# A change to a kernel

A Trainium2 kernel in raw Bass. Each change is traced through the code before it is run; then its result is given, and at the end why.

## The inputs

From the reference program:

~~~python
D_MODEL = 1024
BATCH = 1
SEQ = 512
DEPTH = 1
DEC_BATCH = 8
DEC_SEQ = 16
PAST_LEN = 512
CHUNK = 64
MIX_WIDTH = D_MODEL
HEAD_DIM = 64
ATT_WIDTH = D_MODEL // 2
ATT_HEADS = ATT_WIDTH // HEAD_DIM
CONV_CH = MIX_WIDTH - ATT_WIDTH
CONV_WIDTH = 31
IN_COLS = 3 * ATT_WIDTH + 2 * CONV_CH
Q_BLOCK = 128
PEER_HEADS = 8
PEER_KEY_DIM = 256
PEER_HALF = PEER_KEY_DIM // 2
N_KEYS = 128
N_EXPERTS = N_KEYS * N_KEYS
PEER_TOPK = 16
PEER_TOKEN_BLOCK = 256
EPS = 1e-6
kernel_name = "hybrid_stickbreak_conformer_peer_stream_step"
_drawn_inputs = setup_inputs
def setup_inputs(seed: int = 0) -> dict:
    key = jax.random.key(seed)
    ks = jax.random.split(key, 20)
    f32 = jnp.float32
    nrm = lambda k, shape, s: jax.random.normal(k, shape, f32) * s
    return {
        "x_prompt": nrm(ks[0], (BATCH, SEQ, D_MODEL), 1.0),
        "x_sample": nrm(ks[1], (DEC_BATCH, DEC_SEQ, D_MODEL), 1.0),
        "cache_k": nrm(ks[2], (DEPTH, DEC_BATCH, ATT_HEADS, PAST_LEN, HEAD_DIM), 1.0),
        "cache_v": nrm(ks[3], (DEPTH, DEC_BATCH, ATT_HEADS, PAST_LEN, HEAD_DIM), 1.0),
        "state_conv": nrm(ks[4], (DEPTH, DEC_BATCH, CONV_WIDTH - 1, CONV_CH), 0.5),
        "norm1_g": 1.0 + nrm(ks[5], (DEPTH, D_MODEL), 0.02),
        "w_in": nrm(ks[6], (DEPTH, D_MODEL, IN_COLS), D_MODEL ** -0.5),
        "q_norm_g": 1.0 + nrm(ks[7], (DEPTH, HEAD_DIM), 0.02),
        "k_norm_g": 1.0 + nrm(ks[8], (DEPTH, HEAD_DIM), 0.02),
        "conv_w": nrm(ks[9], (DEPTH, CONV_WIDTH, CONV_CH), CONV_WIDTH ** -0.5),
        "conv_b": nrm(ks[10], (DEPTH, CONV_CH), 0.01),
        "conv_ln_g": 1.0 + nrm(ks[11], (DEPTH, CONV_CH), 0.02),
        "conv_ln_b": nrm(ks[12], (DEPTH, CONV_CH), 0.01),
        "w_out": nrm(ks[13], (DEPTH, MIX_WIDTH, D_MODEL), MIX_WIDTH ** -0.5),
        "norm2_g": 1.0 + nrm(ks[14], (DEPTH, D_MODEL), 0.02),
        "peer_wq": nrm(ks[15], (DEPTH, D_MODEL, PEER_HEADS * PEER_KEY_DIM), D_MODEL ** -0.5),
        "peer_keys": nrm(ks[16], (DEPTH, 2, N_KEYS, PEER_HALF), PEER_HALF ** -0.5),
        "peer_u": nrm(ks[17], (DEPTH, N_EXPERTS, D_MODEL), D_MODEL ** -0.5),
        "peer_v": nrm(ks[18], (DEPTH, N_EXPERTS, D_MODEL), 0.5),
    }
def setup_inputs(seed=0):
    import zlib
    import numpy as np
    out = dict(_drawn_inputs(seed))
    spreads = {}
    factors = {'q_norm_g': 10.691,
     'k_norm_g': 8.655,
     'conv_b': 2.738,
     'conv_ln_b': 11.359,
     'conv_ln_g': 2.724,
     'norm2_g': 2.699}
    for name, (base, spread) in spreads.items():
        noise = np.random.default_rng([zlib.crc32(name.encode()), seed]).standard_normal(out[name].shape)
        drawn = base * np.exp(spread * noise) if base else spread * noise
        out[name] = __import__('jax').numpy.asarray(drawn.astype(out[name].dtype))
    for name, factor in factors.items():
        out[name] = (out[name] * factor).astype(out[name].dtype)
    return out
~~~

## The kernel

This version passes the check below. Parts that the changes do not touch are left out, as marked.

~~~python
from contextlib import ExitStack
import concourse.bass as bass
from concourse import mybir
F32 = mybir.dt.float32
BF16 = mybir.dt.bfloat16
U32 = mybir.dt.uint32
ALU = mybir.AluOpType
ACT = mybir.ActivationFunctionType
AX_X = mybir.AxisListType.X
P = 128
D = 1024
DC = D // P
SEQ = 512
DEC_B, DEC_T = 8, 16
PAST = 512
HEADS, HD = 8, 64
AW = HEADS * HD
CC = AW // P
# ... lines 19 to 21 left out
KR = PAST // P
# ... lines 23 to 30 left out
NT = 1 + SEQ // P
PASSES = [[0, 1], [2, 3, 4]]
TMAX = max(len(t) for t in PASSES) * P
GATE, CONVA, KEY, VAL, QRY = 4, 3, 1, 2, 0
BLOCKS = (GATE, CONVA, KEY, VAL, QRY)
TURNED = (CONVA, KEY, QRY)
# ... lines 37 to 42 stand in the diff
    for p, tiles in enumerate(PASSES):
        n0 = p * WPP
        if p == 0:
            items += [("wload", 0), ("wload", 1)]
        items += [("norm", p, u) for u in tiles] + [("fence", "norm", p)]
        body = []
        for j, blk in enumerate(BLOCKS):
            body += [("proj", p, blk, u) for u in tiles]
# ... lines 51 to 64 stand in the diff
        out, done = [], 0
        for i, it in enumerate(body):
            out.append(it)
# ... lines 68 to 91 left out
    for it, cost in zip(items[start:], costs):
# ... lines 93 to 120 left out
    for it in items:
        if it[0] not in ("dots", "add", "ycopy"):
# ... lines 123 to 129 left out
def trunk(nc, x_prompt, x_sample, cache_k, cache_v, state_conv, norm1_g, w_in, q_norm_g, k_norm_g,
# ... lines 131 to 135 left out
    for it in items:
# ... lines 137 to 144 left out
        return sum(1 for it in of[:upto] if it[2] in blocks)
    ctx = ExitStack()
    with ctx:
        def sb(name, shape, dt=F32):
            return ctx.enter_context(nc.sbuf_tensor(name, shape, dt))
        def sem(name):
            return ctx.enter_context(nc.semaphore(name))
# ... lines 152 to 154 left out
        kT = sb("kT", [P, CC, NT * P])
        v_sb = sb("v_sb", [P, NT, AW])
        q_or_top = sb("q_or_top", [P, CC * TMAX])
        hT = sb("hT", [P, DC, TMAX])
        mixT = sb("mixT", [P, DC, TMAX])
        wbuf = sb("wbuf", [P, 2, DC, 512])
        convP = sb("convP", [P, CC, HIST + SEQ])
        work = sb("work", [P, 4096])
        g2_bc = sb("g2_bc", [P, D])
        diag = sb("diag", [P, 2, GRP, P])
        ident = sb("ident", [P, P])
        neg_ident = sb("neg_ident", [P, P])
        neg_from = sb("neg_from", [P, P])
        neg_after = sb("neg_after", [P, P])
        neg_ones = sb("neg_ones", [P, P])
        mean_ones = sb("mean_ones", [P, P])
        ident_b = sb("ident_b", [P, P], BF16)
        masks = sb("masks", [P, 2 * P], BF16)
        keysT = sb("keysT", [P, 2, NKEY])
        NPR = DC + 3 * CC + 1
        par = sb("par", [P, NPR])
# ... lines 176 to 191 left out
        qT = q_or_top[:, :].rearrange("p (c t) -> p c t", c=CC)
# ... lines 193 to 195 left out
        uflat = u_rows[:, :, :, :].rearrange("p a g d -> p (a g d)")
        vflat = v_rows[:, :, :, :].rearrange("p a g d -> p (a g d)")
        vc = vflat.rearrange("p (s b h r d) -> p s b h r d", s=2, b=DEC_B, h=2, r=KR)
# ... lines 199 to 204 stand in the diff
        key_rows = uflat[:, o + 1664:o + 1920].rearrange("p (a d) -> p a d", a=2)
        kc = tok_rows[:, :, :].rearrange("p a d -> p (a d)").rearrange(
            "p (b r h d) -> p b r h d", b=DEC_B, h=2, r=KR)
        xs = work[:, 0:2 * D].rearrange("p (a d) -> p a d", a=2)
        h2s = work[:, 2 * D:4 * D].rearrange("p (a d) -> p a d", a=2)
        sig = work[:, 0:1536].rearrange("p (a d) -> p a d", a=3)
        raw = work[:, 1536:2560].rearrange("p (a d) -> p a d", a=2)
        sqr = work[:, 2560:3072]
        tsrc = work[:, 3072:4096].rearrange("p (a d) -> p a d", a=2)
# ... lines 214 to 219 stand in the diff
        rest = work[:, 2 * TMAX:2 * TMAX + 3 * P].rearrange("p (a t) -> p a t", a=3)
        cand = work[:, 0:2048].rearrange("p (h c) -> p h c", h=PH)
        eq = work[:, 2048:4096].rearrange("p (j a) -> p j a", a=PK)
# ... lines 223 to 233 left out
        ps = ctx.enter_context(nc.psum_tensor("ps", [P, 4096], F32))
        def bank(b, n=1):
            return ps[:, 512 * b:512 * (b + n)]
# ... lines 237 to 246 left out
        setup_tr = sem("setup_tr")
# ... lines 248 to 260 left out
        head_rstd = sem("head_rstd")
        turn_src = sem("turn_src")
        turn_mm = sem("turn_mm")
# ... lines 264 to 269 stand in the diff
        kturn_ev_act = sem("kturn_ev_act")
        kturn_ev_dve = sem("kturn_ev_dve")
        att_z = sem("att_z")
        att_log = sem("att_log")
        att_l = sem("att_l")
        att_c = sem("att_c")
        att_w = sem("att_w")
        att_o = sem("att_o")
        att_ev = sem("att_ev")
# ... lines 279 to 317 left out
        def last(kind, p, of=None):
# ... lines 319 to 321 left out
        for n, it in enumerate(turned):
# ... lines 323 to 329 left out
        def fence(eng, stage, p):
            if stage == "norm":
                eng.wait_ge(norm_ev, 2 * last("norm", p))
                eng.wait_ge(norm_rstd, 2 * last("norm", p))
            if stage == "proj":
                n = last("proj", p)
                nt = last(None, p, turned)
                eng.wait_ge(proj_read_act, count(projs, n, (GATE, KEY, VAL, QRY)))
# ... lines 338 to 345 left out
            if stage == "att":
                eng.wait_ge(att_ev, last("att", p))
# ... lines 348 to 361 left out
        def wait_stored(eng, sems, n):
            eng.wait_ge(sems[(n - 1) % 2], 16 * ((n + 1) // 2))
        def wslot(n):
# ... lines 365 to 370 stand in the diff
        @block.sync
        def _(sp):
            def load_params():
                r = 0
                for src, n in ((norm1_g, DC), (conv_b, CC), (conv_ln_g, CC), (conv_ln_b, CC)):
                    sp.dma_start(par_rows[r:r + n, :], src[0].rearrange("(c p) -> c p", p=P)).then_inc(params_in, 16)
                    r += n
                for i in range(2):
                    sp.dma_start(par_rows[r:r + 1, HD * i:HD * i + HD], q_norm_g).then_inc(params_in, 16)
                sp.dma_start(tap_rows[0:TAPS, :], conv_w[0]).then_inc(params_in, 16)
                sp.dma_start(key_rows, peer_keys[0].rearrange("a n d -> n a d")).then_inc(params_in, 16)
                sp.dma_start(kg_bc[:, :], k_norm_g.to_broadcast([P, HD])).then_inc(params_in, 16)
            def load_late_params():
# ... lines 384 to 386 left out
                sp.dma_start(g2_bc[:, :], norm2_g.to_broadcast([P, D])).then_inc(hist_in, 16)
                sp.dma_start(conv_sample[0, :, 0:HIST - DEC_T, :],
                             state_conv[0, :, DEC_T:HIST, :]).then_inc(hist_in, 16)
# ... lines 390 to 399 left out
            def load_w(n):
# ... lines 401 to 412 left out
                if j < 5:
                    b = BLOCKS[j]
                    src = w_in[0][:, 512 * b:512 * b + 512]
                elif j < 7:
                    src = w_out[0][:, 512 * (j - 5):512 * (j - 5) + 512]
                else:
                    src = peer_wq[0][:, 512 * (j - 7):512 * (j - 7) + 512]
                sp.dma_start(wslot(n), src.rearrange("(c p) n -> p c n", p=P)).then_inc(w_in_slot[n % 2], 16)
            def store_proj(it):
                _, p, blk, u = it
                if blk == VAL:
                    sp.wait_ge(proj_read_act, count(projs, nth(it), (GATE, KEY, VAL, QRY)))
                    if u == 0:
                        for b in range(DEC_B):
                            sp.dma_start(v_sample[0, b].rearrange("h t d -> t h d"),
                                         v_sb[DEC_T * b:DEC_T * b + DEC_T, 0, :].rearrange(
                                             "p (h d) -> p h d", h=HEADS)).then_inc(v_out, 16)
                    else:
                        sp.dma_start(v_prompt[0, 0, :, (u - 1) * P:u * P, :].rearrange("h t d -> t h d"),
                                     v_sb[:, u, :].rearrange("p (h d) -> p h d", h=HEADS)).then_inc(v_out, 16)
                if blk in TURNED:
# ... lines 434 to 437 left out
                    src = tsrc[:, n % 2, :]
                    if blk == KEY and u == 0:
                        for b in range(DEC_B):
                            sp.dma_start(k_sample[0, b].rearrange("h t d -> t h d"),
                                         src[DEC_T * b:DEC_T * b + DEC_T, :].rearrange(
                                             "p (h d) -> p h d", h=HEADS)).then_inc(turn_out[n % 2], 16)
                    elif blk == KEY:
                        sp.dma_start(k_prompt[0, 0, :, (u - 1) * P:u * P, :].rearrange("h t d -> t h d"),
                                     src.rearrange("p (h d) -> p h d", h=HEADS)).then_inc(turn_out[n % 2], 16)
                    elif u == 0:
                        for b in range(DEC_B):
                            sp.dma_start(conv_sample[0, b, HIST - DEC_T:HIST, :],
                                         src[DEC_T * b:DEC_T * b + DEC_T, :]).then_inc(turn_out[n % 2], 16)
                    else:
                        sp.dma_start(conv_prompt[0, 0], src[P - HIST:P, :]).then_inc(turn_out[n % 2], 16)
            def load_cache(c, what):
                for b in range(DEC_B):
                    if what == "k":
                        if c >= 1:
                            sp.wait_ge(kturn_mm, DEC_B * (c - 1) + b + 1)
                        for h in range(2):
                            sp.dma_start(kc[:, b, :, h, :],
                                         cache_k[0, b, 2 * c + h].rearrange("(p r) d -> p r d", r=KR)
# ... lines 461 to 467 stand in the diff
            def store_out(it):
                n, u = nth(it), it[2]
                sp.wait_ge(out_add, n)
# ... lines 471 to 473 left out
            def load_peer_rows(t):
# ... lines 475 to 477 left out
                else:
                    sp.wait_ge(kturn_mm, DEC_B * (HEADS // 2))
# ... lines 480 to 488 left out
            for i, it in enumerate(items):
# ... lines 490 to 503 left out
                elif kind == "projend" and it[1] == 0:
                    load_cache(0, "v")
                    load_cache(1, "v")
                elif kind == "kturn":
                    c, b = it[1:]
# ... lines 509 to 518 stand in the diff
                    if it[2] == PASSES[it[1]][0]:
                        load_x(it)
                        load_x(("out", it[1], PASSES[it[1]][1]))
                    elif it[2] != PASSES[it[1]][1]:
# ... lines 523 to 531 left out
            sp.wait_ge(v_out, 16 * (DEC_B + NT - 1))
# ... lines 533 to 535 left out
        def _(pool):
# ... lines 537 to 576 left out
            for t in range(NT):
                pool.wait_ge(pick_done, nth(("pick", slot_in_pass[t][0], t)))
                first = 1 if t == 0 else 0
# ... lines 580 to 586 left out
        def _(pe):
            def setup():
# ... lines 589 to 596 left out
                ins.then_inc(setup_tr, 1)
            def history():
                pe.wait_ge(hist_in, 16 * 3)
                for a in range(2):
# ... lines 601 to 605 left out
                    ins.then_inc(setup_tr, 1)
            def norm(it):
# ... lines 608 to 616 left out
            def proj(it):
                _, p, blk, u = it
                n = nth(it)
                ts = slot_in_pass[u][1]
                wn = p * WPP + BLOCKS.index(blk)
                wait_weights(pe, wn)
                if n >= 5:
# ... lines 624 to 626 left out
                    else:
                        pe.wait_ge(proj_read_act, count(projs, n - 4, (GATE, KEY, VAL, QRY)))
# ... lines 629 to 633 left out
            def turn(it):
# ... lines 635 to 638 left out
                for c in range(CC):
                    ins = pe.transpose(bank(4 + n % 2)[:, c * P:(c + 1) * P], tsrc[:, n % 2, c * P:(c + 1) * P],
                                       ident[:, :])
                ins.then_inc(turn_mm, 1)
            def kturn(it):
                _, c, b = it
                n = nth(it)
                pe.wait_ge(kc_in[b], 32 * (c + 1))
                if n >= 3:
                    pe.wait_ge(kturn_ev_act if (n - 3) % 2 == 0 else kturn_ev_dve, (n - 3) // 2 + 1)
# ... lines 649 to 679 stand in the diff
                        q0 = max(kb - 1, 0) * P
                        z = bank(zb + min(kb, 2))
                        o = 2 * P if kb == 3 else 0
                        if kb >= 1:
                            pe.matmul(z[:, o:o + P], ident_b[:, :], masks[:, P:2 * P], start=(kb < 3), stop=False,
                                      skip_group_check=True)
                        if kb in (1, 2):
                            pe.matmul(z[:, P:TMAX - q0], kT[rows, c, (kb + 1) * P:(kb + 2) * P],
                                      qT[rows, c, q0 + P:TMAX], start=False, stop=False, skip_group_check=True)
                            ins = pe.matmul(z[:, 0:P], kT[rows, c, (kb + 1) * P:(kb + 2) * P],
                                            qT[rows, c, q0:q0 + P], start=False, stop=False, skip_group_check=True)
                        else:
                            ins = pe.matmul(z[:, o:o + TMAX - q0], kT[rows, c, (kb + 1) * P:(kb + 2) * P],
                                            qT[rows, c, q0:TMAX], start=(kb == 0), stop=False,
# ... lines 694 to 714 stand in the diff
                        if kb <= 1:
                            return ls[:, kb, q0:TMAX]
                        if kb == 2:
                            return ls[:, 2, q0 - P:2 * P]
                        return ls[:, 2, 2 * P:3 * P]
                    for kb in range(4):
                        q0 = max(kb - 1, 0) * P
                        z = bank(zb + min(kb, 2))
                        base = (2 * P if kb == 3 else 0) - q0
                        for j in range(kb, 4):
                            qj = max(j - 1, 0) * P
                            ins = pe.matmul(z[:, base + qj:base + TMAX], (neg_from if j == kb else neg_ones)[:, :],
# ... lines 727 to 733 stand in the diff
                lo = HD * (h % 2)
# ... lines 735 to 750 stand in the diff
                        q0 = max(kb - 1, 0) * P
                        w = (ws[:, kb, :] if kb <= 1 else ws[:, 2, 0:2 * P] if kb == 2 else ws[:, 2, 2 * P:3 * P])
                        ins = pe.matmul(orow[:, q0:TMAX], v_sb[:, kb + 1, head], w, start=(kb == 0), stop=(kb == 3),
                                        skip_group_check=True)
                ins.then_inc(att_o, 1)
# ... lines 756 to 768 left out
            def out_mms(it, half):
                _, p, u = it
                ts = slot_in_pass[u][1]
                wn = p * WPP + 5 + half
                wait_weights(pe, wn)
# ... lines 774 to 784 left out
            def query(p, m):
                n = UNITS * p + m + 1
                t = len(PASSES[p]) * P
                wn = p * WPP + 7 + m // 4
                wait_weights(pe, wn)
# ... lines 790 to 815 left out
            def seed(t):
# ... lines 817 to 819 left out
                for j in range(2):
                    ins = pe.matmul(y_ps[:, 512 * j:512 * j + 512], ident[:, :],
                                    tok_rows[:, 2 + t % 2, 512 * j:512 * j + 512], start=True, stop=False,
                                    skip_group_check=True)
                ins.then_inc(seeded, 1)
            def add(t, g):
# ... lines 826 to 828 left out
            for i, it in enumerate(items):
# ... lines 830 to 845 left out
                elif kind == "kturn":
                    kturn(it)
                elif kind == "att":
                    scores(it[1], it[2])
# ... lines 850 to 856 stand in the diff
                    ln(it[1])
                elif kind == "outhalf":
                    out_mms(it, 0)
# ... lines 860 to 879 left out
        def _(act):
# ... lines 881 to 897 left out
            def norm(it):
# ... lines 899 to 908 left out
            def proj(it):
                _, p, blk, u = it
# ... lines 911 to 915 left out
                if blk == GATE:
                    act.wait_ge(norm_rstd, 2 * last("norm", p))
                    use("exp ln")
                    s = sig[:, ts, :]
                    nc.scalar.activation(s, b, ACT.Exp, scale=rstd[:, 1, u:u + 1]).then_inc(proj_read_act, 1)
                    act.wait_ge(proj_read_act, count(projs, n, (GATE, KEY, VAL, QRY)))
                    then(nc.scalar.activation(s, s, ACT.Ln, bias=1.0))
                    nc.scalar.activation(s, s, ACT.Exp, scale=-1.0).then_inc(gate_made, 1)
                elif blk == VAL:
                    nc.scalar.activation(v_sb[:, u, :], b, ACT.Copy, scale=rstd[:, 0, u:u + 1]).then_inc(proj_read_act, 1)
                else:
# ... lines 927 to 929 left out
                    nc.scalar.activation(raw[:, r % 2, :], b, ACT.Copy, scale=rstd[:, 0, u:u + 1]).then_inc(proj_read_act, 1)
                    act.wait_ge(head_ms, r)
                    rms(hs8[:, :], 1.0 / HD, hs8[:, :]).then_inc(head_rstd, 1)
            def turn_copy(it):
                _, p, blk, u = it
                n, ts = turned.index(it), slot_in_pass[u][1]
                act.wait_ge(turn_mm, n + 1)
# ... lines 937 to 942 stand in the diff
                    for c in range(CC):
                        ins = nc.scalar.copy(convS[:, c, :, HIST:HIST + DEC_T],
                                             src[:, c, :].rearrange("p (b t) -> p b t", b=DEC_B))
                else:
# ... lines 947 to 978 stand in the diff
                then(nc.scalar.activation(s, s, ACT.Exp, scale=-1.0))
                nc.scalar.activation(s, s, ACT.Ln, bias=1.0).then_inc(att_log, 1)
            def ln(p):
                t = len(PASSES[p]) * P
                act.wait_ge(ln_dve, 4 * p + 1)
                nc.scalar.activation(lnsq[:, :, 0:t], mixT[:, CC:2 * CC, 0:t], ACT.Square).then_inc(ln_act, 1)
# ... lines 985 to 987 left out
                nc.scalar.activation(lnr[:, 0:t], lnr[:, 0:t], ACT.Exp, scale=-0.5).then_inc(ln_act, 1)
                act.wait_ge(ln_dve, 4 * p + 2)
                for c in range(CC):
                    nc.scalar.activation(mixT[:, CC + c, 0:t], mixT[:, CC + c, 0:t], ACT.Identity,
                                         scale=par[:, DC + CC + c:DC + CC + c + 1],
                                         bias=par[:, DC + 2 * CC + c:DC + 2 * CC + c + 1]).then_inc(ln_act, 1)
# ... lines 994 to 997 left out
                nc.scalar.activation(e4, e4, ACT.Exp, scale=-1.0).then_inc(ln_act, 1)
            def out(it):
# ... lines 1000 to 1002 left out
                first = it[2] == PASSES[it[1]][0]
                if n >= 3:
                    act.wait_ge(out_tr, n - 2 if not first else n - 1)
                    wait_stored(act, h2_out, n - 2 if not first else n - 1)
# ... lines 1007 to 1016 left out
            def query_copy(p, m):
# ... lines 1018 to 1022 left out
                nc.scalar.copy(qh[:, m % 2, 0:t], bank(m % 2)[:, 0:t]).then_inc(query_ev, 1)
# ... lines 1024 to 1033 left out
            def diag_group(half, n):
# ... lines 1035 to 1037 left out
                for k in range(GRP):
                    ins = nc.scalar.activation(diag[:, half, k, :], ident[:, :], ACT.Copy,
                                               scale=coef[:, half, k:k + 1])
                ins.then_inc(diag_done, 1)
            def y_copy(t):
                act.wait_ge(v_used, NGRP * (t + 1))
                act.wait_ge(seeded, t + 1)
                nc.scalar.copy(tok_rows[:, 2 + t % 2, :], y_ps).then_inc(y_read, 1)
# ... lines 1046 to 1048 left out
            for it in vector_items:
# ... lines 1050 to 1054 left out
                elif kind == "fence":
                    fence(act, it[1], it[2])
                    if it[1] == "norm" and it[2] == 0:
                        act.wait_ge(setup_tr, 3)
# ... lines 1059 to 1070 left out
                    turn_copy(("proj", it[1], BLOCKS[-1], PASSES[it[1]][-1]))
                elif kind == "kturn":
                    c, b = it[1:]
# ... lines 1074 to 1088 stand in the diff
                    ln(it[1])
                elif kind == "out":
                    out(it)
# ... lines 1092 to 1113 left out
        def _(dve):
# ... lines 1115 to 1120 left out
            def setup():
# ... lines 1122 to 1125 left out
                dve.wait_ge(setup_tr, 1)
# ... lines 1127 to 1132 left out
            def norm(it):
# ... lines 1134 to 1136 left out
                for j in range(2):
                    src = bank(2 * (n % 2) + j).rearrange("p (c t) -> p c t", c=4)
# ... lines 1139 to 1146 left out
            def proj(it):
                _, p, blk, u = it
# ... lines 1149 to 1159 left out
                elif blk in (KEY, QRY):
                    t = turned.index(it)
                    r = count(projs, n, (KEY, QRY))
                    dve.wait_ge(proj_read_act, count(projs, n, (GATE, KEY, VAL, QRY)))
                    src = raw[:, r % 2, :]
                    then(v.tensor_tensor(sqr, src, src, ALU.mult))
                    v.tensor_reduce(hs8[:, :], sqr.rearrange("p (h d) -> p h d", h=HEADS), AX_X,
                                    ALU.add).then_inc(head_ms, 1)
# ... lines 1168 to 1180 left out
            def conv(p, w):
# ... lines 1182 to 1187 left out
                for c in range(CC):
# ... lines 1189 to 1192 left out
                    else:
                        parts.append((c, convP[:, c, P + w:P + w + TMAX], mixT[:, CC + c, 0:TMAX]))
                base = 0 if p == 0 else 2 * CC * TAPS
                for i, (c, src, acc) in enumerate(parts):
                    if w:
                        dve.wait_ge(conv_step, base + len(parts) * (w - 1) + i + 1)
                        v.scalar_tensor_tensor(out=acc, in0=src, scalar=tapw[:, c, w:w + 1], in1=acc,
                                               op0=ALU.mult, op1=ALU.add).then_inc(conv_step, 1)
                    else:
# ... lines 1202 to 1212 stand in the diff
                    l = lsum.rearrange("p (a t) -> p a t", a=3)
                dve.wait_ge(att_log, n)
                if h >= 1:
                    dve.wait_ge(att_c, n - 1)
                ins = v.scalar_tensor_tensor(out=l, in0=z, scalar=0.0, in1=s, op0=ALU.max, op1=ALU.add)
# ... lines 1218 to 1225 stand in the diff
            def ln(p):
                t = len(PASSES[p]) * P
                c4 = mixT[:, CC:2 * CC, 0:t]
                dve.wait_ge(ln_mm, 2 * p + 1)
                v.tensor_tensor(c4, c4, bank(1)[:, 0:t].unsqueeze(1).to_broadcast([P, CC, t]),
# ... lines 1231 to 1240 left out
            def out(it):
# ... lines 1242 to 1245 left out
                v.tensor_tensor(xs[:, m % 2, :], xs[:, m % 2, :], bank(2 * slot_in_pass[u][1], 2), ALU.add).then_inc(out_add, 1)
# ... lines 1247 to 1338 left out
            for it in vector_items:
                kind = it[0]
                if kind == "setup":
                    setup()
                elif kind == "norm":
# ... lines 1344 to 1349 stand in the diff
                    c, b = it[1:]
# ... lines 1351 to 1358 stand in the diff
                    att(it[1], it[2])
                elif kind == "ln":
                    ln(it[1])
# ... lines 1362 to 1388 left out
def kernel(**inputs):
# ... lines 1390 to 1394 left out
    for name in _INS:
        a = _np.ascontiguousarray(inputs[name])
        arrays[f"in_{name}_dram"] = a
        args.append(nc.dram_tensor(f"in_{name}_dram", a.shape, F32, kind="ExternalInput").ap())
    for i, shape in enumerate(_OUTS):
        args.append(nc.dram_tensor(f"out_{i}_dram", shape, F32, kind="ExternalOutput").ap())
# ... lines 1401 to 1403 left out
~~~

## The check

Each version is built for the chip and then run in the instruction-level simulator with its race detector on. The run must end, and the outputs must be finite and agree with the reference within bounds. A version can fail by a data race, a semaphore race, a deadlock, NaN or inf, wrong values, a read of memory that it has not written, or a refusal by the build. The simulator fills memory that was never written with NaN and refuses most reads of bytes that still belong to an earlier tile. The race detector takes semaphore waits and drains, with what follows from them, as order. Queue order serves between TensorE's matmuls and transposes, except in the row-tile case below; on another engine it does not order a compute instruction's write after an earlier compute instruction's read, whatever the distance. It also counts as data races, when nothing orders them, two engines on one PSUM bank and 32-partition quadrant, reads included; two matmuls from different row tiles of one tiling mode into one bank and quadrant; and two Pool instructions in which different Q7 cores both read or both write the same 16 partitions, the cores being counted from each operand's start partition. A wait on an engine's compute instruction covers its earlier compute instructions. Most reads of SBUF or PSUM bytes last written under another tensor's name are refused, padding included.

## Change 1, to the kernel above

~~~diff
--- before.py
+++ after.py
@@ -37,6 +37,8 @@
 WPP = len(BLOCKS) + 2 + 4
 PICK_STEPS = 4
 COST = {"norm": 4, "proj": 7, "att": 4, "attsum": 4, "ln": 9, "outhalf": 8, "out": 9, "query": 6.5, "pickstep": 7, "pick": 7}
+def att_units(p):
+    return HEADS // 2 if p == 0 else HEADS
 def plan():
     items = [("setup",)]
     peers = [(t, g) for t in (0, 1) for g in range(NGRP)]
@@ -51,14 +53,14 @@
             body.append(("wload", n0 + j + 2))
         body.append(("projend", p))
         body.append(("fence", "proj", p))
-        for h in range(HEADS):
-            if p == 0 and h % 2 == 0:
-                body += [("kturn", h // 2, b) for b in range(DEC_B)]
+        for h in range(att_units(p)):
+            if p == 0:
+                body += [("kturn", h, b) for b in range(DEC_B)]
             body.append(("att", p, h))
             if h >= 1:
                 body.append(("attsum", p, h - 1))
         body.append(("attend", p))
-        body.append(("attsum", p, HEADS - 1))
+        body.append(("attsum", p, att_units(p) - 1))
         first = 2 * len(tiles) + 2 + 1
         taps = [("conv", p, w) for w in range(TAPS)]
         slots = [i for i in range(first, len(body)) if body[i][0] in ("proj", "att", "attsum")]
@@ -199,6 +201,7 @@
         kTc = uflat[:, 0:4096].rearrange("p (b r k) -> p b r k", b=DEC_B, r=KR)
         convS = uflat[:, 4096:4096 + CC * DEC_B * 46].rearrange("p (c b w) -> p c b w", c=CC, b=DEC_B)
         o = 4096 + CC * DEC_B * 46
+        q_pairs = uflat[:, o:o + 1024].rearrange("p (c b h t) -> p c b h t", c=CC, b=DEC_B, h=2)
         hist_rows = uflat[:, o:o + 1024].rearrange("p (a c) -> p a c", a=2)
         tap_rows = uflat[:, o + 1024:o + 1536]
         par_rows = uflat[:, o + 1536:o + 1664]
@@ -214,6 +217,8 @@
         soft = work[:, 0:1152]
         lsum = work[:, 1152:2304]
         wts = work[:, 2304:3456]
+        lsum2 = work[:, 0:1536]
+        wts2 = work[:, 2304:3840]
         lnsq = work[:, 0:CC * TMAX].rearrange("p (c t) -> p c t", c=CC)
         lnr = work[:, CC * TMAX:CC * TMAX + TMAX]
         qh = work[:, 0:2 * TMAX].rearrange("p (a t) -> p a t", a=2)
@@ -264,6 +269,7 @@
         turn_ev = sem("turn_ev")
         turn_out = [sem("turn_out0"), sem("turn_out1")]
         v_out = sem("v_out")
+        q_pairs_clear = sem("q_pairs_clear")
         kc_in = [sem(f"kc_in{b}") for b in range(DEC_B)]
         vc_in = [sem("vc_in0"), sem("vc_in1")]
         kturn_mm = sem("kturn_mm")
@@ -365,6 +371,8 @@
             return wbuf[:, n % 2, :, :]
         def wait_weights(eng, n):
             eng.wait_ge(w_in_slot[n % 2], 16 * (n // 2 + 1))
+        def unit(p, h):
+            return h + 1 + sum(att_units(i) for i in range(p))
         def z_banks(p, h):
             return 3 * (h % 2)
         block = ctx.enter_context(nc.Block())
@@ -461,7 +469,7 @@
                                          ).then_inc(kc_in[b], 16)
                     else:
                         if c >= 2 and b == 0:
-                            sp.wait_ge(att_o, 2 * (c - 1))
+                            sp.wait_ge(att_o, c - 1)
                         sp.dma_start(vc[:, c % 2, b, :, :, :].rearrange("p h r d -> p h (r d)"),
                                      cache_v[0, b, 2 * c:2 * c + 2].rearrange("h (p r) d -> p h (r d)", r=KR)
                                      ).then_inc(vc_in[c % 2], 16)
@@ -509,10 +517,8 @@
                     if b == DEC_B - 1:
                         if c + 1 < HEADS // 2:
                             load_cache(c + 1, "k")
-                elif kind == "att" and it[1] == 0 and it[2] % 2 == 0 and it[2] >= 2:
-                    c = it[2] // 2 + 1
-                    if 2 <= c < HEADS // 2:
-                        load_cache(c, "v")
+                elif kind == "attsum" and it[1] == 0 and it[2] + 2 < att_units(0):
+                    load_cache(it[2] + 2, "v")
                 elif kind == "fence":
                     fence(sp, it[1], it[2])
                 elif kind == "out":
@@ -649,31 +655,38 @@
                 if n <= 2:
                     pe.wait_ge(turn_ev, last(None, 0, turned))
                 for r in range(KR):
-                    ins = pe.transpose(bank(2 + 3 * (b % 2))[:, r * P:(r + 1) * P], kc[:, b, r, :, :].rearrange("p h d -> p (h d)"), ident[:, :])
+                    ins = pe.transpose(bank(6 + b % 2)[:, r * P:(r + 1) * P],
+                                       kc[:, b, r, :, :].rearrange("p h d -> p (h d)"), ident[:, :])
                 ins.then_inc(kturn_mm, 1)
             def scores(p, h):
-                n = HEADS * p + h + 1
+                n = unit(p, h)
                 zb = z_banks(p, h)
                 if h >= 2:
                     pe.wait_ge(att_ev, n - 2)
                 c, lo = h // 2, HD * (h % 2)
                 rows = slice(lo, lo + HD)
                 if p == 0:
+                    c = h
                     pe.wait_ge(kturn_ev_act, (DEC_B // 2) * (c + 1))
                     pe.wait_ge(kturn_ev_dve, (DEC_B // 2) * (c + 1))
-                    first = True
+                    q2 = q_pairs[:, c, :, :, :].rearrange("p b h t -> p (b h t)")
                     for r in range(KR):
                         for b in range(DEC_B):
-                            o = r * P + b * DEC_T
-                            pe.matmul(bank(zb)[:, o:o + DEC_T], kTc[rows, b, r, :],
-                                      qT[rows, c, b * DEC_T:(b + 1) * DEC_T],
-                                      start=first, stop=False, skip_group_check=True)
-                            first = False
-                    pe.matmul(bank(zb + 1)[:, 0:2 * P], ident_b[:, :], masks[:, :], start=True, stop=False,
-                              skip_group_check=True)
+                            o = (r % 2) * 2 * P + b * 2 * DEC_T
+                            pe.matmul(bank(zb + r // 2)[:, o:o + 2 * DEC_T], kTc[:, b, r, :],
+                                      q2[:, b * 2 * DEC_T:(b + 1) * 2 * DEC_T],
+                                      start=(r % 2 == 0 and b == 0), stop=False, skip_group_check=True)
+                    zn = bank(zb + 2)
+                    pe.matmul(zn[:, 0:2 * P].rearrange("p (b h t) -> p b h t", b=DEC_B, h=2), ident_b[:, :],
+                              masks[:, 0:P].rearrange("p (b t) -> p b t", b=DEC_B).unsqueeze(2)
+                              .to_broadcast([P, DEC_B, 2, DEC_T]), start=True, stop=False, skip_group_check=True)
+                    pe.matmul(zn[:, 0:2 * P], kT[:, c, 0:P], q2, start=False, stop=False, skip_group_check=True)
                     for i in range(2):
-                        ins = pe.matmul(bank(zb + 1)[:, i * P:(i + 1) * P], kT[rows, c, i * P:(i + 1) * P],
-                                        qT[rows, c, i * P:(i + 1) * P], start=False, stop=False,
+                        zp = zn[:, (2 + i) * P:(3 + i) * P]
+                        rows = slice(HD * i, HD * i + HD)
+                        pe.matmul(zp, ident_b[:, :], masks[:, P:2 * P], start=False, stop=False,
+                                  skip_group_check=True)
+                        ins = pe.matmul(zp, kT[rows, c, P:2 * P], qT[rows, c, P:2 * P], start=False, stop=False,
                                         skip_group_check=True)
                 else:
                     for kb in range(4):
@@ -694,21 +707,22 @@
                                             skip_group_check=True)
                 ins.then_inc(att_z, 1)
             def weigh(p, h):
-                n = HEADS * p + h + 1
+                n = unit(p, h)
                 zb = z_banks(p, h)
                 c = h // 2
                 pe.wait_ge(att_l, n)
                 if p == 0:
-                    za, zn = bank(zb), bank(zb + 1)
-                    pe.matmul(za, neg_ident[:, :], lsum[:, 0:KR * P], start=False, stop=False, skip_group_check=True)
-                    pe.matmul(za.rearrange("p (r t) -> p r t", r=KR), neg_after[:, :],
-                              lsum[:, 0:P].unsqueeze(1).to_broadcast([P, KR, P]),
-                              start=False, stop=False, skip_group_check=True)
-                    pe.matmul(za.rearrange("p (r t) -> p r t", r=KR), neg_ones[:, :],
-                              lsum[:, KR * P:(KR + 1) * P].unsqueeze(1).to_broadcast([P, KR, P]),
-                              start=False, stop=True, skip_group_check=True)
-                    ins = pe.matmul(zn[:, 0:2 * P], neg_from[:, :], lsum[:, KR * P:(KR + 2) * P],
-                                    start=False, stop=True, skip_group_check=True)
+                    for j in range(2):
+                        z2 = bank(zb + j).rearrange("p (r t) -> p r t", r=2)
+                        pe.matmul(bank(zb + j), neg_ident[:, :], lsum2[:, 512 * j:512 * j + 512], start=False,
+                                  stop=False, skip_group_check=True)
+                        pe.matmul(z2, neg_after[:, :], lsum2[:, 0:2 * P].unsqueeze(1).to_broadcast([P, 2, 2 * P]),
+                                  start=False, stop=False, skip_group_check=True)
+                        pe.matmul(z2, neg_ones[:, :],
+                                  lsum2[:, 8 * P:10 * P].unsqueeze(1).to_broadcast([P, 2, 2 * P]),
+                                  start=False, stop=True, skip_group_check=True)
+                    ins = pe.matmul(bank(zb + 2), neg_from[:, :], lsum2[:, 8 * P:12 * P], start=False, stop=True,
+                                    skip_group_check=True)
                 else:
                     ls = lsum.rearrange("p (a t) -> p a t", a=3)
                     def part(kb, q0):
@@ -727,7 +741,7 @@
                                             part(j, qj), start=False, stop=(j == 3), skip_group_check=True)
                 ins.then_inc(att_c, 1)
             def sum_values(p, h):
-                n = HEADS * p + h + 1
+                n = unit(p, h)
                 zb = z_banks(p, h)
                 c = h // 2
                 pe.wait_ge(att_w, n)
@@ -735,16 +749,22 @@
                 head = slice(h * HD, (h + 1) * HD)
                 orow = bank(zb)[lo:lo + HD, :]
                 if p == 0:
+                    c = h
                     pe.wait_ge(vc_in[c % 2], 16 * DEC_B * (c // 2 + 1))
-                    pe.matmul(orow[:, 0:P], v_sb[:, 0, head], wts[:, KR * P:(KR + 1) * P], start=True, stop=False,
-                              skip_group_check=True)
-                    for b in range(DEC_B):
-                        for r in range(KR):
-                            o = r * P + b * DEC_T
-                            pe.matmul(orow[:, b * DEC_T:(b + 1) * DEC_T], vc[:, c % 2, b, h % 2, r, :],
-                                      wts[:, o:o + DEC_T], start=False, stop=(r == KR - 1), skip_group_check=True)
-                    ins = pe.matmul(orow[:, P:2 * P], v_sb[:, 1, head], wts[:, (KR + 1) * P:(KR + 2) * P],
-                                    start=False, stop=True, skip_group_check=True)
+                    wn = wts2[:, 8 * P:10 * P].rearrange("p (b h t) -> p b h t", b=DEC_B, h=2)
+                    for i in range(2):
+                        orow = bank(zb)[HD * i:HD * i + HD, :]
+                        head = slice((2 * c + i) * HD, (2 * c + i + 1) * HD)
+                        pe.matmul(orow[:, 0:P].rearrange("p (b t) -> p b t", b=DEC_B), v_sb[:, 0, head],
+                                  wn[:, :, i, :], start=True, stop=False, skip_group_check=True)
+                        for b in range(DEC_B):
+                            for r in range(KR):
+                                o = r * 2 * P + b * 2 * DEC_T + i * DEC_T
+                                pe.matmul(orow[:, b * DEC_T:(b + 1) * DEC_T], vc[:, c % 2, b, i, r, :],
+                                          wts2[:, o:o + DEC_T], start=False, stop=(r == KR - 1),
+                                          skip_group_check=True)
+                        ins = pe.matmul(orow[:, P:2 * P], v_sb[:, 1, head], wts2[:, (10 + i) * P:(11 + i) * P],
+                                        start=False, stop=True, skip_group_check=True)
                 else:
                     ws = wts.rearrange("p (a t) -> p a t", a=3)
                     for kb in range(4):
@@ -850,7 +870,7 @@
                     if it[2] >= 1:
                         weigh(it[1], it[2] - 1)
                 elif kind == "attend":
-                    weigh(it[1], HEADS - 1)
+                    weigh(it[1], att_units(it[1]) - 1)
                 elif kind == "attsum":
                     sum_values(it[1], it[2])
                 elif kind == "ln":
@@ -937,6 +957,14 @@
                 src = bank(4 + n % 2).rearrange("p (c t) -> p c t", c=CC)
                 if blk == KEY:
                     ins = nc.scalar.copy(kT[:, :, u * P:(u + 1) * P], src)
+                elif blk == QRY and u == 0:
+                    act.wait_ge(q_pairs_clear, 1)
+                    for h in range(2):
+                        rows = slice(HD * h, HD * h + HD)
+                        for c in range(CC):
+                            ins = nc.scalar.activation(q_pairs[rows, c, :, h, :],
+                                                       src[rows, c, :].rearrange("p (b t) -> p b t", b=DEC_B),
+                                                       ACT.Copy, scale=par[rows, NPR - 1:NPR])
                 elif blk == QRY:
                     ins = nc.scalar.activation(qT[:, :, ts * P:(ts + 1) * P], src, ACT.Copy, scale=par[:, NPR - 1:NPR])
                 elif u == 0:
@@ -947,32 +975,37 @@
                     ins = nc.scalar.copy(convP[:, :, HIST + (u - 1) * P:HIST + u * P], src)
                 ins.then_inc(turn_ev, 1)
             def weights(p, h):
-                n = HEADS * p + h + 1
+                n = unit(p, h)
                 act.wait_ge(att_c, n)
                 if n >= 2:
                     act.wait_ge(att_o, n - 1)
                 use("exp ln")
                 if p == 0:
-                    z, w = bank(z_banks(p, h), 2)[:, 0:(KR + 2) * P], wts[:, 0:(KR + 2) * P]
+                    z, w = bank(z_banks(p, h), 3), wts2
                 else:
                     z = bank(z_banks(p, h), 3).rearrange("p (a t) -> p a t", a=3)[:, :, 0:TMAX]
                     w = wts.rearrange("p (a t) -> p a t", a=3)
                 nc.scalar.activation(w, z, ACT.Exp).then_inc(att_w, 1)
             def head_copy(p, h):
-                n = HEADS * p + h + 1
+                n = unit(p, h)
                 t = len(PASSES[p]) * P
                 lo = HD * (h % 2)
                 act.wait_ge(att_o, n)
+                if p == 0:
+                    nc.scalar.copy(mixT[:, h, 0:t], bank(z_banks(p, h))[:, 0:t]).then_inc(att_ev, 1)
+                    return
                 nc.scalar.copy(mixT[lo:lo + HD, h // 2, 0:t], bank(z_banks(p, h))[lo:lo + HD, 0:t]).then_inc(att_ev, 1)
             def softplus_tail(p, h):
-                n = HEADS * p + h + 1
+                n = unit(p, h)
                 if p == 0:
-                    z, s = bank(z_banks(p, h), 2)[:, 0:(KR + 2) * P], soft[:, 0:(KR + 2) * P]
+                    z, s = bank(z_banks(p, h), 3), lsum2
                 else:
                     z = bank(z_banks(p, h), 3).rearrange("p (a t) -> p a t", a=3)[:, :, 0:TMAX]
                     s = soft.rearrange("p (a t) -> p a t", a=3)
                 act.wait_ge(att_z, n)
-                if n >= 2:
+                if p == 0 and h >= 1:
+                    act.wait_ge(att_c, n - 1)
+                elif n >= 2:
                     act.wait_ge(att_l, n - 1)
                 use("exp ln")
                 then(nc.scalar.activation(s, z, ACT.Abs))
@@ -1074,15 +1107,15 @@
                     if b % 2 == 0:
                         act.wait_ge(kturn_mm, nth(it))
                         if c >= 1 and b == 0:
-                            act.wait_ge(att_z, 2 * c)
+                            act.wait_ge(att_z, c)
                         nc.scalar.copy(kTc[:, b, :, :].rearrange("p r k -> p (r k)"),
-                                       bank(2)).then_inc(kturn_ev_act, 1)
+                                       bank(6)).then_inc(kturn_ev_act, 1)
                 elif kind == "att":
                     softplus_tail(it[1], it[2])
                     if it[2] >= 1:
                         weights(it[1], it[2] - 1)
                 elif kind == "attend":
-                    weights(it[1], HEADS - 1)
+                    weights(it[1], att_units(it[1]) - 1)
                 elif kind == "attsum":
                     head_copy(it[1], it[2])
                 elif kind == "ln":
@@ -1202,11 +1235,10 @@
                         v.tensor_scalar(acc, src, tapw[:, c, 0:1], par[:, DC + c:DC + c + 1], ALU.mult,
                                         ALU.add).then_inc(conv_step, 1)
             def att(p, h):
-                n = HEADS * p + h + 1
+                n = unit(p, h)
                 dve.wait_ge(att_z, n)
                 if p == 0:
-                    w = (KR + 2) * P
-                    z, s, l = bank(z_banks(p, h), 2)[:, 0:w], soft[:, 0:w], lsum[:, 0:w]
+                    z, s, l = bank(z_banks(p, h), 3), lsum2, lsum2
                 else:
                     z = bank(z_banks(p, h), 3).rearrange("p (a t) -> p a t", a=3)[:, :, 0:TMAX]
                     s = soft.rearrange("p (a t) -> p a t", a=3)
@@ -1218,8 +1250,8 @@
                 if p == 0:
                     then(ins)
                     for r in range(KR - 2, -1, -1):
-                        ins = v.tensor_tensor(lsum[:, r * P:(r + 1) * P], lsum[:, r * P:(r + 1) * P],
-                                              lsum[:, (r + 1) * P:(r + 2) * P], ALU.add)
+                        ins = v.tensor_tensor(lsum2[:, 2 * r * P:2 * (r + 1) * P], lsum2[:, 2 * r * P:2 * (r + 1) * P],
+                                              lsum2[:, 2 * (r + 1) * P:2 * (r + 2) * P], ALU.add)
                         if r:
                             then(ins)
                 ins.then_inc(att_l, 1)
@@ -1344,6 +1376,10 @@
                     norm(it)
                 elif kind == "fence":
                     fence(dve, it[1], it[2])
+                    if it[1] == "norm" and it[2] == 0:
+                        dve.wait_ge(setup_tr, 3)
+                        v.memset(q_pairs[:, :, :, :, :].rearrange("p c b h t -> p (c b h t)"),
+                                 0.0).then_inc(q_pairs_clear, 1)
                 elif kind == "proj":
                     proj(it)
                 elif kind == "kturn":
@@ -1351,8 +1387,8 @@
                     if b % 2 == 1:
                         dve.wait_ge(kturn_mm, nth(it))
                         if c >= 1 and b == 1:
-                            dve.wait_ge(att_z, 2 * c)
-                        v.tensor_copy(kTc[:, b, :, :].rearrange("p r k -> p (r k)"), bank(5)).then_inc(kturn_ev_dve, 1)
+                            dve.wait_ge(att_z, c)
+                        v.tensor_copy(kTc[:, b, :, :].rearrange("p r k -> p (r k)"), bank(7)).then_inc(kturn_ev_dve, 1)
                 elif kind == "conv":
                     conv(it[1], it[2])
                 elif kind == "att":
~~~

### Trace

1. The hunks, in order.
- `att_units`, `plan`, both `attend` hunks: pass 0 has 4 pair-units instead of 8 heads, with 8 `kturn` items before each.
- `q_pairs`: new view of `uflat[:, o:o + 1024]`, the bytes of `hist_rows`; new semaphore `q_pairs_clear`.
- `lsum2` = `work[0:1536]`, `wts2` = `work[2304:3840]`.
- `unit(p, h)`: pass 0 gives 1..4, pass 1 gives 5..12.
- SP: the value-cache wait becomes `att_o >= c - 1`, issued at `attsum`.
- PE `kturn`: transposes move from banks 2/5 to 6/7.
- PE `scores`, `weigh`, `sum_values`, p == 0: banks `zb..zb+2`, two heads per unit.
- ACT `turn_copy` fills `q_pairs`; `weights`, `softplus_tail` use three banks, `head_copy` one; the kturn copy reads bank 6.
- DVE `att` works in place on `lsum2`; memset of `q_pairs`; the kturn copy reads bank 7.

2. Space and views. No tensor is allocated; all new names are views of `uflat` and `work`. `lsum2` ends at 1536 and `wts2` spans 2304..3840, inside 4096 and disjoint. `q_pairs` holds 4·8·2·16 = 1024 elements.

3. Who writes `q_pairs` before PE reads it? DVE waits `setup_tr >= 3`. `setup` gives one increment and `history` two, so the PE reads of `hist_rows` have completed before the memset. ACT waits `q_pairs_clear >= 1`, then writes rows 0..63 of half 0 and rows 64..127 of half 1; the other halves stay zero. PE waits `turn_ev` for the last turn of pass 0 in `kturn` (n <= 2), ahead of `scores`. `qT[.., 0:P]` is no longer written in pass 0, and `scores` now reads only `qT[rows, c, P:2 * P]`, written for u = 1. Every read has a writer.

4. Unit counts. ACT's copy into `kTc` for c = 1 waits `att_z >= 1`, the scores of unit 1, which read the old `kTc`; c = 3 waits 3. DVE does the same at b = 1. `scores` waits both evacuation semaphores at 4(c+1). SP loads `vc` slot 0 for c = 2 after `att_o >= 1` (sum_values of c = 0) and slot 1 for c = 3 after `att_o >= 2`. PE waits `vc_in[c % 2]` at 128, 128, 256, 256. The `k` load for c = 2 is issued at `kturn(1,7)`, before `attsum(0,0)` on SP, and sum_values(0,0) needs only loads from `projend`. No cycle forms. `fence("att")` uses `last("att", p)`, which follows the plan: 4 and 12.

5. Can PE stall on its own order? PE runs kturn 0, scores 0, kturn 1, scores 1, weigh 0, sum 0, kturn 2, scores 2. ACT runs softplus 0, kturn 1 copies, then softplus 1, which waits `att_z >= 2` and `att_c >= 1`. weigh 0 needs `att_l >= 1`, which DVE gives from softplus 0. ACT's weights 0 follows and releases sum 0. All waits can be met.

6. `lsum2` in place. ACT writes it for unit n after `att_c >= n - 1`, the last PE read of the previous contents, itself behind `att_l >= n - 1`. DVE waits `att_log >= n` before it reads `z` and rewrites `lsum2`. `wts2` is rewritten after `att_o >= n - 1`. At the switch to pass 1, unit 5 waits `att_l >= 4` only, and `soft` overlaps `lsum2`, but unit 5 also waits `att_z >= 5`, a PE instruction later than weigh 3. That wait covers the read.

7. Engines sharing banks. Unit h uses banks 0..2 or 3..5. `scores` for h = 2 waits `att_ev >= 1`, ACT's `head_copy` of unit 1, which comes after ACT's read of all three banks in `weights` and, through `att_c`, after DVE's read. Banks 3..5 at h = 1 last held turns (4, 5), covered by the `turn_ev` wait. Banks 6/7 alternate with b, and n >= 3 waits for the copy of n − 2. The banks of `proj` and the use of 6/7 by other stages are left out.

8. Written-bits in `scores`. r = 0, b = 0 starts bank `zb`; r = 2, b = 0 starts `zb + 1`. Offsets run 0, 32, … 224, then 256 … 480, disjoint. In `zn` the first mask matmul has `start=True` on all 128 partitions and clears the bank; the matmul with `kT[:, c, 0:P]` accumulates on columns 0..255. The masks into columns 256..383 and 384..511 find clear bits and overwrite, and the score matmuls add. In `sum_values` each `i` starts on its own two quadrants, so head 1 leaves head 0's bits alone. The arithmetic holds.

9. Layout in `weigh` and `sum_values`. Block r occupies `lsum2[256r:256r+256]`, matching bank `zb + r // 2`, column (r % 2)·256. The new-token block is 1024..1280 = `8 * P:10 * P`; prompt blocks are `(10 + i) * P`. The offset `r * 2 * P + b * 2 * DEC_T + i * DEC_T` for r = 3, b = 7, i = 1 is 1008, the last 16 columns of block 3. `mixT[:, h, 0:t]` takes both heads. Indices agree.

10. Neighbours on PE at the end of `scores`, p == 0. The loop over `i` issues four matmuls into `zn`:
- mask, K = 128, columns 256..383;
- `kT[0:64, c, P:2P]` × `qT[0:64, …]`, K = 64 from partition 0, output partitions 0..127;
- mask, K = 128, columns 384..511;
- `kT[64:128, …]` × `qT[64:128, …]`, K = 64 from partition 64, output partitions 0..127.

The Trainium skill, "TensorE: Matmul & The Clock Gate", ties the row tile to the operands' start partition. The second and fourth are therefore 64-row matmuls with the same 128-column output, on row tiles 0 and 64, both writing bank `zb + 2` in all four quadrants. Is anything besides queue order between them? No `wait_ge` and no drain stands inside the loop, and `att_z` is incremented only by the last one. The Trainium skill, "PSUM — Partial Sum Buffer", states that different row tiles may not write one bank at once, that software has to synchronise them, and that a different address in the same bank and quadrant still collides. The check excludes row tiles from queue order and counts semaphore waits and drains as order; the mask matmul in between is neither. In the old code `rows` was fixed for the whole unit, so one bank saw one row tile until a semaphore chain handed it on. The pair is first met at unit 1, c = 0, bank 2, and again in every pass-0 unit.

11. Remaining operands. `sum_values` contracts over 128 partitions and differs by column tile, on disjoint quadrants. The largest matmul output is 512 fp32, one bank. The mask matmul has bf16 for both operands; its moving pattern is 4-D with a zero step, where the old code used 3-D broadcasts, and the Trainium skill does not say how many dims a matmul operand may have. ACT's `par[rows, …]` scale starts on the partition of its input. DVE's `scalar_tensor_tensor` has one PSUM input.

12. Weighing. Counts, aliasing, written-bits and indices close in steps 3 to 9. A build refusal of the 4-D broadcast operand would come earlier but rests on nothing printed. The two K = 64 matmuls of step 10 are unordered on every schedule unless the detector treats the intervening full-array matmul as a separator, which the stated rules do not grant. The run is expected to stop in the first `scores(0, 0)` with a data race on bank 2.

Verdict before the run: it fails with a data race (chance of passing: 22 in 100).

### Result

The version failed with a data race.

~~~text
PsumBankConflict: PSUM bank conflict (core 0): PE WRITE(ps) and the earlier PE WRITE(ps) both use PSUM bank 2, partitions 0-31, and nothing orders them: the earlier instruction is PE instruction #203 and engine PE is only synchronized with PE instructions through #167. PSUM collision: two Tensor Engine matmuls from different row tiles (stationary operands at SBUF partitions 0 and 64, tiling mode 64x128) write the same PSUM bank quadrant (partitions 0-127 and 0-127) without ordering. The PE array runs different row tiles of one tiling mode concurrently; on trn2 this is NRT error 1004 (PSUM_COLLISION) at 4 or more fp32 columns per matmul and silently wrong sums at 1-2 columns.
Prior Instruction I-1248 :  PE Matmult out=[dt.float32@ps_set+1280:[[4096, 128], [1, 128]]] in=[dt.float32@q_or_top_set+128:[[1536, 64], [1, 128]], dt.float32@kT_set+128:[[2560, 64], [1, 128]]] start_tensor_calc=False stop_tensor_calc=False tile_size=(64, 128) tile_position=(0, 0) 
Current Instruction I-1250 :  PE Matmult out=[dt.float32@ps_set+1408:[[4096, 128], [1, 128]]] in=[dt.float32@q_or_top_set+98432:[[1536, 64], [1, 128]], dt.float32@kT_set+163968:[[2560, 64], [1, 128]]] start_tensor_calc=False stop_tensor_calc=False tile_size=(64, 128) tile_position=(64, 0)  update:S[att_z]++1
~~~

## Trying a fix

Step 10 found it. PE #203 is I-1248, row tile (0, 0), columns 256..383 of bank 2; I-1250 is row tile (64, 0), columns 384..511, and carries `att_z`. PE is synchronized only through #167, so the repair tried here orders the second K = 64 matmul after the first one's completion.

~~~diff
--- before.py
+++ after.py
@@ -271,4 +271,5 @@
         v_out = sem("v_out")
         q_pairs_clear = sem("q_pairs_clear")
+        row_tile_done = sem("row_tile_done")
         kc_in = [sem(f"kc_in{b}") for b in range(DEC_B)]
         vc_in = [sem("vc_in0"), sem("vc_in1")]
@@ -687,6 +688,10 @@
                         pe.matmul(zp, ident_b[:, :], masks[:, P:2 * P], start=False, stop=False,
                                   skip_group_check=True)
+                        if i == 1:
+                            pe.wait_ge(row_tile_done, n)
                         ins = pe.matmul(zp, kT[rows, c, P:2 * P], qT[rows, c, P:2 * P], start=False, stop=False,
                                         skip_group_check=True)
+                        if i == 0:
+                            ins.then_inc(row_tile_done, 1)
                 else:
                     for kb in range(4):
~~~

The wait sits directly before the row-64 matmul and counts the row-0 matmul of the same unit. `unit(0, h)` is 1..4 and each unit gives one increment, so PE cannot stall on it, and each later increment follows the earlier wait. Reuse of a bank two units later lies behind `att_ev`. The change needs one more semaphore. The remaining risk is a fault in left-out lines, such as other users of banks 6 and 7, which the early stop hid. Chance of passing: 84 in 100.

The patched version passed the check.

The run confirms that the race on bank 2 is gone and that the build and the simulator find no other fault; the patched version was not run on a chip. The patch cures the fault, because the wait counts the first matmul's completion. It gives up any overlap of the two 64-row matmuls in each pass-0 unit and keeps the pairing of heads. The printed code shows no other place to mend.

## Why change 1 failed

The deciding rule is that two matmuls from different row tiles of one tiling mode may not write one PSUM bank quadrant without ordering. It comes from the message and from the Trainium skill, "PSUM — Partial Sum Buffer". Before the change, `lo` and `z_banks` both followed `h % 2`, so each score bank received one 64-row tile only.

A chip may be exposed too, if the two overlap in spite of the mask matmul between them: by the message, overlap at 4 or more fp32 columns gives error 1004, and these matmuls write 128 (not run on a chip).

The trace in hindsight. Step 10 decided it, naming the two matmuls and the bank where they first meet.

Step 12's doubt is settled: the detector does not treat the mask matmul between the two as a separator. Step 11's doubt is settled too: the 4-D broadcast operand built, since the run reached the simulator. Step 11 is false on one point: the skill's page "SBUF — State Buffer" does give the form of a compute operand, a start address with a 4-D layout of steps and counts, and the mask's pattern fits it.

Step 3 rested on the partly left-out bodies of `setup` and `history`, step 4 on the left-out body of `last`, and step 7 on left-out bank use. The patched version differs from the failing one only by `row_tile_done`, its wait and its increment, so the simulator found no fault in those places. The trace named no second fault.

To carry over. When a change merges two heads into one unit, list each matmul with fewer than 128 contraction rows by operand start partition and output bank. Two row tiles of one tiling mode writing the same bank and quadrant need a semaphore wait or a drain that orders the second after the first's completion, even on disjoint columns and with another matmul in between.
